# A change to a kernel

A Trainium2 kernel in Tile for eight cores. Each change is traced through the code before it is run; then its result is given, and at the end why.

## The inputs

From the reference program:

~~~python
D_MODEL = 1024
BATCH = 1
SEQ = 1024
DEPTH = 2
N_A = DEPTH // 2
N_B = DEPTH - N_A
HEAD_DIM = 64
N_HEADS = D_MODEL // HEAD_DIM
N_META = 16
BLOCK = 128
PAD = BLOCK - N_META
D_DECAY_LORA = max(32, int(round(1.8 * D_MODEL ** 0.5 / 32)) * 32)
D_AAA_LORA = max(32, int(round(1.8 * D_MODEL ** 0.5 / 32)) * 32)
D_MV_LORA = max(32, int(round(1.3 * D_MODEL ** 0.5 / 32)) * 32)
D_GATE_LORA = max(32, int(round(0.6 * D_MODEL ** 0.8 / 32)) * 32)
D_FF = int(math.ceil(8 * D_MODEL / 3 / 256)) * 256
CONV_WIDTH = 3
GN_EPS = 64e-5
RMS_EPS = 1e-6
kernel_name = "yoco_rwkv7_stickbreaking_hybrid"
~~~

The reference program's inputs, by name, type and shape, before any split over the cores:

~~~text
x: bfloat16 [1, 1024, 1024]
meta_tokens: bfloat16 [16, 1024]
norm_mix_g: bfloat16 [2, 1024]
norm_ffn_g: bfloat16 [2, 1024]
ffn_up: bfloat16 [2, 1024, 5632]
ffn_conv_w: bfloat16 [2, 3, 5632]
ffn_conv_b: bfloat16 [2, 5632]
ffn_down: bfloat16 [2, 2816, 1024]
rw_mix: bfloat16 [1, 6, 1024]
rw_wr: bfloat16 [1, 1024, 1024]
rw_wk: bfloat16 [1, 1024, 1024]
rw_wv: bfloat16 [1, 1024, 1024]
rw_wo: bfloat16 [1, 1024, 1024]
rw_w0: bfloat16 [1, 1024]
rw_w1: bfloat16 [1, 1024, 64]
rw_w2: bfloat16 [1, 64, 1024]
rw_a0: bfloat16 [1, 1024]
rw_a1: bfloat16 [1, 1024, 64]
rw_a2: bfloat16 [1, 64, 1024]
rw_g1: bfloat16 [1, 1024, 160]
rw_g2: bfloat16 [1, 160, 1024]
rw_kk: bfloat16 [1, 1024]
rw_ka: bfloat16 [1, 1024]
rw_rk: bfloat16 [1, 16, 64]
rw_lnx_g: bfloat16 [1, 1024]
rw_lnx_b: bfloat16 [1, 1024]
rw_v0: bfloat16 [0, 1024]
rw_v1: bfloat16 [0, 1024, 32]
rw_v2: bfloat16 [0, 32, 1024]
kv_norm_g: bfloat16 [1024]
sb_wk: bfloat16 [1024, 1024]
sb_wv: bfloat16 [1024, 1024]
sb_wq: bfloat16 [1, 1024, 1024]
sb_wo: bfloat16 [1, 1024, 1024]
final_norm_g: bfloat16 [1024]
~~~

## The kernel

This version passes the check below.

~~~python
from contextlib import ExitStack
import numpy as np
import concourse.bass as bass
from concourse import mybir
from concourse.kernels.custom_comms.mesh import tile_mesh_alltoall_device
from concourse.libnrt import PhysicalAddress, get_dma_mask_from_physical, logical_to_physical_core_id
AF = mybir.ActivationFunctionType
OP = mybir.AluOpType
BF = mybir.dt.bfloat16
HF = mybir.dt.float16
F32 = mybir.dt.float32
G8 = [list(range(8))]
L, D, NM, T, NC_ = 1040, 1024, 16, 130, 8
E0 = T + 4
E1 = T + 2
FF, F2 = 2816, 5632
C = 64
NCH = 17
LP = NCH * C
NPAIR = 9
LN2 = float(np.log(2.0))
GN_EPS, RMS_EPS = 64e-5, 1e-6
def input_shard_spec():
    ax = ("core_a", "core_b", "hbm")
    return {
        "rw_kk": (None, ax),
        "rw_ka": (None, ax),
        "rw_rk": (None, ax, None),
        "rw_lnx_g": (None, ax),
        "rw_lnx_b": (None, ax),
    }
def _consts():
    p = np.arange(128)[:, None]
    c = np.arange(128)[None, :]
    same = (p // 64) == (c // 64)
    ident = (p == c).astype(np.float32)
    pm, cm = p % 64, np.arange(64)[None, :]
    lt, le, gt = ((pm < cm).astype(np.float32), (pm <= cm).astype(np.float32), (pm > cm).astype(np.float32))
    bones = same.astype(np.float32)
    i64 = ((p % 64) == np.arange(64)[None, :]).astype(np.float32)
    nst = -(p > c).astype(np.float32)
    nstc = -(p <= c).astype(np.float32)
    am = (p < c).astype(np.float32)
    parts = dict(ident=ident, mask=np.concatenate([lt, le, lt, le, gt], 1), bones=bones, i64=i64, nst=nst, nstc=nstc, am=am)
    offs, cols, o = {}, [], 0
    for k, v in parts.items():
        offs[k] = (o, v.shape[1])
        cols.append(v)
        o += v.shape[1]
    return np.ascontiguousarray(np.concatenate(cols, 1).astype(np.float16)), offs
def kernel(tc, ins, outs):
    nc = tc.nc
    V, A, P, PE = nc.vector, nc.scalar, nc.gpsimd, nc.tensor
    pid = nc.partition_id()
    s1 = (pid + 7) // 8
    flip = [0]
    def evac(out, in_):
        flip[0] ^= 1
        if flip[0]:
            A.copy(out, in_)
        else:
            V.tensor_copy(out, in_)
    cnp, coff = _consts()
    cdram = nc.inline_tensor(cnp, name="consts")
    cpool = tc.sbuf_pool(name="cpool", bufs=1)
    wpool = tc.sbuf_pool(name="wpool", bufs=12)
    with cpool as cp, wpool as wp:
        def slab_rows(w2d, k0, n=4, gate=None, gate_fn=None):
            t = wp.tile([128, 4, 1024], BF, name="slab", tag="slab")
            if gate is not None:
                (gate_fn or P.tensor_copy)(t[0:1, 0, 0:1], gate)
            nc.sync.dma_start(out=t[:, 0:n, :], in_=w2d[k0 * 128:(k0 + n) * 128, :].rearrange("(k p) n -> p k n", p=128))
            return t
        def slab_cols(w2d, c0, gate=None):
            t = wp.tile([128, 8, 512], BF, name="slabc", tag="slab")
            if gate is not None:
                P.tensor_copy(t[0:1, 0, 0:1], gate)
            nc.sync.dma_start(out=t[:], in_=w2d[:, c0:c0 + 512].rearrange("(k p) n -> p k n", p=128))
            return t
        def two(w2d, gate=None, gate_fn=None):
            return [slab_rows(w2d, 0, gate=gate, gate_fn=gate_fn), slab_rows(w2d, 4)]
        def ksl(slabs, kt, m):
            return slabs[kt // 4][:, kt % 4, m * 128:(m + 1) * 128]
        cst = cp.tile([128, cnp.shape[1]], HF, name="cst")
        A.dma_start(out=cst[:, 0:128], in_=cdram[:, 0:128])
        A.preload_act_table_set("natural_log_exp_and_others")
        def cc(name):
            o, n = coff[name]
            return cst[:, o:o + n]
        ident = cc("ident")
        identb = cp.tile([128, 128], BF, name="identb")
        V.tensor_copy(identb[:], ident)
        ones = cp.tile([128, 128], BF, name="ones")
        V.memset(ones[:], 1.0)
        mb = cp.tile([128, E0], BF, name="mb")
        V.memset(mb[:], 1.0)
        V.memset(mb[:, 0:2], 0.0)
        epsr = cp.tile([128, 1], F32, name="epsr")
        V.memset(epsr[:], RMS_EPS)
        epsg = cp.tile([128, 1], F32, name="epsg")
        V.memset(epsg[:], GN_EPS)
        bkk = cp.tile([128, 1], F32, name="bkk")
        V.memset(bkk[:], 10.0 * LN2)
        H = cp.tile([128, 8, E0], F32, name="H")
        VT = cp.tile([128, 112], F32, name="VT")
        CV = [cp.tile([128, 4, 44], F32, name=f"CV{i}") for i in range(2)]
        YG = cp.tile([128, 4 + LP], HF, name="YG")
        V.memset(YG[:, 0:4], 0.0)
        rstack = ExitStack()
        rp = rstack.enter_context(tc.sbuf_pool(name="rcv", bufs=1))
        rcv = {}
        for nme in "kvrg":
            rcv[nme] = rp.tile([128, LP], HF, name=f"r_{nme}")
            P.memset(rcv[nme][:, L:LP], 0.0)
        rwa = rp.tile([128, 2, LP], HF, name="r_wa")
        P.memset(rwa[:, :, L:LP], 0.0)
        p1stack = ExitStack()
        p1 = p1stack.enter_context(tc.sbuf_pool(name="p1", bufs=1))
        AR = p1.tile([128, 2, LP], BF, name="AR")
        ARc = AR[:].rearrange("p a (c s) -> p a c s", s=C)
        PP = p1.tile([128, NCH, C + 1], F32, name="PP")
        aF = p1.tile([128, NCH, C], HF, name="aF")
        bt = p1.tile([128, NCH, C], BF, name="bt")
        kt = p1.tile([128, NCH, C], BF, name="kt")
        bh = p1.tile([128, NCH, C], HF, name="bh")
        kh = p1.tile([128, NCH, C], HF, name="kh")
        bvb = p1.tile([128, LP], HF, name="bvb")
        SS = p1.tile([128, NCH + 1, C], HF, name="SS")
        ch = lambda t: t[:].rearrange("p (c s) -> p c s", s=C)
        fl = lambda t: t[:].rearrange("p c s -> p (c s)")
        by8 = lambda ap: ap[:, 0:L].rearrange("p (r t) -> p r t", r=8)
        rv = {n: ch(rcv[n]) for n in rcv}
        pieces = [(0, 512), (512, 512), (1024, 64)]
        ET = mybir.EngineType
        with tc.sbuf_pool(name="p0", bufs=1) as sp, tc.psum_pool(name="q0", bufs=8) as pp, tc.manual_schedule(engines={ET.PE, ET.Activation, ET.DVE, ET.SP}):
            def bank(dt=F32):
                return pp.tile([128, 512 if dt is F32 else 1024], dt, name="bk", tag="bk")
            xa = sp.tile([128, 1024], BF, name="xa")
            xm = sp.tile([22, 1024], BF, name="xm")
            offx = nc.s_assert_within(pid * T - 20 * s1, 0, 890, skip_runtime_bounds_check_because="core 0 starts at 0, core 7 at 890")
            xin = ins["x"][0]
            vA = sp.tile([64, 128], BF, name="vA")
            vB = sp.tile([37, 128], BF, name="vB")
            nc.sync.dma_start(out=xa[:], in_=xin[bass.ds(offx, 128), :])
            nc.sync.dma_start(out=xm[0:6, :], in_=xin[bass.ds(offx + 128, 6), :])
            nc.sync.dma_start(out=xm[6:22, :], in_=ins["meta_tokens"][:, :])
            A.dma_start(out=vA[0:16, :], in_=ins["norm_mix_g"][:].flatten().rearrange("(r p) -> r p", p=128))
            A.dma_start(out=vA[16:64, :], in_=ins["rw_mix"][:].flatten().rearrange("(r p) -> r p", p=128))
            w1t = sp.tile([128, 8, 64], BF, name="w1t")
            a1t = sp.tile([128, 8, 64], BF, name="a1t")
            g1t = sp.tile([128, 8, 160], BF, name="g1t")
            w2t = sp.tile([65, 1024], BF, name="w2t")
            a2t = sp.tile([65, 1024], BF, name="a2t")
            g2a = sp.tile([128, 1024], BF, name="g2a")
            g2b = sp.tile([32, 1024], BF, name="g2b")
            nc.sync.dma_start(out=w1t[:], in_=ins["rw_w1"][0].rearrange("(k p) n -> p k n", p=128))
            nc.sync.dma_start(out=a1t[:], in_=ins["rw_a1"][0].rearrange("(k p) n -> p k n", p=128))
            nc.sync.dma_start(out=g1t[:], in_=ins["rw_g1"][0].rearrange("(k p) n -> p k n", p=128))
            nc.sync.dma_start(out=w2t[0:64, :], in_=ins["rw_w2"][0])
            nc.sync.dma_start(out=a2t[0:64, :], in_=ins["rw_a2"][0])
            nc.sync.dma_start(out=w2t[64:65, :], in_=ins["rw_w0"][:])
            nc.sync.dma_start(out=a2t[64:65, :], in_=ins["rw_a0"][:])
            wk = two(ins["rw_wk"][0])
            wr = [slab_rows(ins["rw_wr"][0], 0)]
            nc.sync.dma_start(out=cst[:, 128:], in_=cdram[:, 128:])
            wr.append(slab_rows(ins["rw_wr"][0], 4))
            def vec(nm, r0, n):
                nc.sync.dma_start(out=vB[r0:r0 + n, :], in_=ins[nm][:].flatten().rearrange("(r p) -> r p", p=128))
            for i, nm in enumerate(("rw_kk", "rw_ka", "rw_rk", "rw_lnx_g", "rw_lnx_b")):
                vec(nm, 32 + i, 1)
            wv = [slab_rows(ins["rw_wv"][0], 0)]
            for nm, r0, n in (("norm_ffn_g", 0, 16), ("kv_norm_g", 16, 8), ("final_norm_g", 24, 8)):
                vec(nm, r0, n)
            wv.append(slab_rows(ins["rw_wv"][0], 4))
            nc.sync.dma_start(out=g2a[:], in_=ins["rw_g2"][0, 0:128, :])
            nc.sync.dma_start(out=g2b[:], in_=ins["rw_g2"][0, 128:160, :])
            cvr = sp.tile([88, 2, 2, 128], BF, name="cvr")
            for l in range(2):
                nc.sync.dma_start(out=cvr[:, l, 0, :], in_=ins["ffn_conv_w"][l, 0:2, :].flatten().rearrange("(r p) -> r p", p=128))
                nc.sync.dma_start(out=cvr[0:44, l, 1, :], in_=ins["ffn_conv_w"][l, 2, :].rearrange("(r p) -> r p", p=128))
                nc.sync.dma_start(out=cvr[44:88, l, 1, :], in_=ins["ffn_conv_b"][l, :].rearrange("(r p) -> r p", p=128))
            P.memset(kh[:], 1.0)
            P.memset(kh[:, :, 0:1], 0.0)
            P.memset(SS[:, 0, :], 0.0)
            P.memset(PP[:, :, 0:1], 1.0)
            b = bank(BF)
            PE.transpose(b[:, 0:64], vA[:], identb[0:64, 0:64])
            vt = sp.tile([128, 64], F32, name="vt")
            vtb = sp.tile([128, 64], BF, name="vtb")
            V.tensor_copy(vt[:], b[:, 0:64])
            V.tensor_copy(vtb[:], b[:, 0:64])
            V.tensor_copy(VT[:, 0:16], vt[:, 0:16])
            sq = sp.tile([128, 1024], BF, name="sq")
            ss = sp.tile([128, 2], F32, name="ss")
            V.memset(ss[:], 1.0)
            A.activation(sq[:], xa[:], AF.Square, accum_out=ss[:, 0:1])
            nm_ = sp.tile([22, 1024], HF, name="nm_")
            V.scalar_tensor_tensor(nm_[:], xm[:], 1.0, xm[:], OP.mult, OP.mult, accum_out=ss[0:22, 1:2])
            rs = sp.tile([128, 2], F32, name="rs")
            A.activation(rs[:], ss[:], AF.Ln, scale=1.0 / D, bias=epsr[:])
            A.activation(rs[:], rs[:], AF.Exp, scale=-0.5)
            na = sp.tile([128, 1024], HF, name="na")
            V.tensor_scalar(na[:], xa[:], rs[:, 0:1], None, OP.mult)
            V.tensor_scalar(nm_[:], xm[:], rs[0:22, 1:2], None, OP.mult)
            def vb(i, n, k=8):
                return vtb[:, i:i + k].unsqueeze(2).to_broadcast([128, k, n])
            xpn = sp.tile([128, 8, 154], HF, name="xpn")
            V.memset(xpn[:, :, 0:4], 0.0)
            b2 = bank(HF)
            for k in range(8):
                PE.transpose(b2[:, k * 22:(k + 1) * 22], nm_[:, k * 128:(k + 1) * 128], ident[0:22, 0:22])
            for q in range(2):
                b = bank(HF)
                for k in range(4 * q, 4 * q + 4):
                    PE.transpose(b[:, (k % 4) * 128:(k % 4 + 1) * 128], na[:, k * 128:(k + 1) * 128], ident)
                if q == 0:
                    V.tensor_tensor(xpn[:, 0:4, 20:148], b[:, 0:512].rearrange("p (k t) -> p k t", k=4), vb(0, 128, 4), OP.mult)
                else:
                    for k in range(4, 8):
                        A.activation(xpn[:, k, 20:148], b[:, (k % 4) * 128:(k % 4 + 1) * 128], AF.Copy, scale=vt[:, k:k + 1])
            b2v = b2[:, 0:176].rearrange("p (k t) -> p k t", k=8)
            V.tensor_tensor(xpn[:, :, 148:154], b2v[:, :, 0:6], vb(0, 6), OP.mult)
            V.tensor_tensor(xpn[:, :, 4:20], b2v[:, :, 6:22], vb(0, 16), OP.mult)
            off = 20 * s1
            ng = sp.tile([128, 8, T], HF, name="ng")
            dx = sp.tile([128, 8, T], HF, name="dx")
            V.tensor_copy(ng[:], xpn[:, :, bass.ds(off + 4, T)])
            V.tensor_tensor(dx[:], xpn[:, :, bass.ds(off + 3, T)], ng[:], OP.subtract)
            def mix_tile():
                return sp.tile([128, 8, T], HF, name="mx", tag="mx", bufs=4)
            def mixed_v(i):
                m = mix_tile()
                for k in range(8):
                    V.scalar_tensor_tensor(m[:, k, :], dx[:, k, :], vt[:, 16 + 8 * i + k:17 + 8 * i + k], ng[:, k, :], OP.mult, OP.add)
                return m
            def mixed_a(i):
                m = mix_tile()
                for k in range(8):
                    A.activation(m[:, k, :], dx[:, k, :], AF.Copy, scale=vt[:, 16 + 8 * i + k:17 + 8 * i + k])
                V.tensor_tensor(m[:], m[:], ng[:], OP.add)
                return m
            def mixed_p(i):
                m = mix_tile()
                P.tensor_tensor(m[:], dx[:], vb(16 + 8 * i, T), OP.mult)
                P.tensor_tensor(m[:], m[:], ng[:], OP.add)
                return m
            sndt = [wp.tile([128, 4096], HF, name="slabh", tag="slab") for _ in range(2)]
            snd = {}
            swa = sndt[0][:, 0:16 * T].rearrange("p (a k t) -> p a k t", k=8, a=2)
            for i, nme in enumerate("krvg"):
                o = 16 * T if i == 0 else (i - 1) * 8 * T
                snd[nme] = sndt[1 if i else 0][:, o:o + 8 * T].rearrange("p (k t) -> p k t", k=8)
            def a2a(nme):
                tile_mesh_alltoall_device(tc, by8(rcv[nme]), snd[nme], replica_groups=G8)
            xg = mixed_p(5)
            xw = mixed_v(1)
            xaa = mixed_a(4)
            b = bank()
            for k in range(8):
                PE.matmul(b[0:64, 0:T], w1t[:, k, :], xw[:, k, :], start=(k == 0), stop=(k == 7))
            b2 = bank()
            for k in range(8):
                PE.matmul(b2[0:64, 0:T], a1t[:, k, :], xaa[:, k, :], start=(k == 0), stop=(k == 7))
            tw = sp.tile([65, T], HF, name="tw")
            ta = sp.tile([65, T], HF, name="ta")
            V.memset(tw[64:65, :], 1.0)
            V.memset(ta[64:65, :], 1.0)
            A.activation(tw[0:64, :], b[0:64, 0:T], AF.Tanh)
            A.copy(ta[0:64, :], b2[0:64, 0:T])
            xk = mixed_v(2)
            for ia, (nme, w2, tt, sc) in enumerate((("w", w2t, tw, -0.5 * float(np.exp(-0.5))), ("a", a2t, ta, -0.5))):
                tmp = sp.tile([128, 8, T], F32, name="tmp", bufs=2)
                for g in range(3):
                    m0, n = 3 * g, min(3, 8 - 3 * g)
                    b = bank()
                    for j in range(n):
                        PE.matmul(b[:, j * T:(j + 1) * T], w2[:, (m0 + j) * 128:(m0 + j + 1) * 128], tt[:], start=True, stop=True)
                    A.activation(tmp[:, m0:m0 + n, :], b[:, 0:n * T].rearrange("p (m t) -> p m t", m=n), AF.Tanh, scale=0.5)
                V.tensor_scalar(swa[:, ia], tmp[:], sc, sc, OP.mult, OP.add)
            tile_mesh_alltoall_device(tc, rwa[:, :, 0:L].rearrange("p a (r t) -> p a r t", r=8), swa, "R P a S F -> S P a R F", replica_groups=G8)
            b = bank()
            for k in range(8):
                PE.matmul(b[:, 0:T], g1t[:, k, 0:128], xg[:, k, :], start=(k == 0), stop=(k == 7))
            b2 = bank()
            for k in range(8):
                PE.matmul(b2[0:32, 0:T], g1t[:, k, 128:160], xg[:, k, :], start=(k == 0), stop=(k == 7))
            tg1 = sp.tile([128, T], HF, name="tg1")
            tg2 = sp.tile([32, T], HF, name="tg2")
            A.activation(tg1[:], b[:, 0:T], AF.Tanh, scale=0.5)
            A.activation(tg2[:], b2[0:32, 0:T], AF.Tanh, scale=0.5)
            A.preload_act_table_set("natural_log_exp_and_others")
            P.tensor_scalar(tg1[:], tg1[:], 0.5, 0.5, OP.mult, OP.add)
            P.tensor_scalar(tg2[:], tg2[:], 0.5, 0.5, OP.mult, OP.add)
            xr = mixed_p(0)
            xv = mixed_v(3)
            def proj(dst, slabs, src, g0=0, g1=3):
                for g in range(g0, g1):
                    m0, n = 3 * g, min(3, 8 - 3 * g)
                    b = bank()
                    for j in range(n):
                        for k in range(8):
                            PE.matmul(b[:, j * T:(j + 1) * T], ksl(slabs, k, m0 + j), src[:, k, :], start=(k == 0), stop=(k == 7))
                    evac(dst[:, m0:m0 + n, :], b[:, 0:n * T].rearrange("p (m t) -> p m t", m=n))
            proj(snd["k"], wk, xk)
            a2a("k")
            xpr = sp.tile([128, 8, 154], BF, name="xpr")
            P.memset(xpr[:, :, 0:4], 0.0)
            b = bank(BF)
            for k in range(8):
                PE.transpose(b[:, k * 128:(k + 1) * 128], xa[:, k * 128:(k + 1) * 128], identb[:])
            b2 = bank(BF)
            for k in range(8):
                PE.transpose(b2[:, k * 22:(k + 1) * 22], xm[:, k * 128:(k + 1) * 128], identb[0:22, 0:22])
            A.copy(xpr[:, :, 20:148], b[:].rearrange("p (k t) -> p k t", k=8))
            b2v = b2[:, 0:176].rearrange("p (k t) -> p k t", k=8)
            A.copy(xpr[:, :, 148:154], b2v[:, :, 0:6])
            A.copy(xpr[:, :, 4:20], b2v[:, :, 6:22])
            P.tensor_copy(H[:], xpr[:, :, bass.ds(off, E0)])
            b = bank(BF)
            PE.transpose(b[:, 0:37], vB[:], identb[0:37, 0:37])
            V.tensor_copy(VT[:, 16:53], b[:, 0:37])
            kkv, kav, rkv, lgv, lbv = (VT[:, 48 + i:49 + i] for i in range(5))
            cum = wp.tile([128, 2048], F32, name="slabf", tag="slab")[:, 0:LP]
            Pinv = wp.tile([128, 2048], F32, name="slabf", tag="slab")[:, 0:LP].rearrange("p (c s) -> p c s", s=C)
            rn = wp.tile([128, 2048], F32, name="slabf", tag="slab")[:, 0:LP]
            hb = wp.tile([128, 4096], HF, name="slabh", tag="slab")
            kknf, nbf = (hb[:, i * LP:(i + 1) * LP] for i in (1, 2))
            V.memset(nbf[:, L:LP], 0.0)
            Ph, kkn, nb = (hb[:, i * LP:(i + 1) * LP].rearrange("p (c s) -> p c s", s=C) for i in range(3))
            cumc = cum.rearrange("p (c s) -> p c s", s=C)
            V.tensor_tensor_scan(cum, fl(kh), rwa[:, 0, :], 0.0, OP.mult, OP.add)
            A.activation(PP[:, :, 1:C + 1], cumc, AF.Exp)
            A.activation(Pinv, cumc, AF.Exp, scale=-1.0)
            kam = sp.tile([128, 2], F32, name="kam")
            V.tensor_scalar(kam[:, 0:1], kav, -1.0, None, OP.mult)
            V.tensor_scalar(kam[:, 1:2], kav, -1.0, 1.0, OP.mult, OP.add)
            t1 = aF
            V.tensor_scalar(by8(fl(t1)), by8(rwa[:, 1, :]), kam[:, 0:1], kam[:, 1:2], OP.mult, OP.add)
            proj(snd["r"], wr, xr)
            a2a("r")
            k2 = sp.tile([128, NCH, C], HF, name="k2")
            V.memset(fl(k2)[:, L:LP], 0.0)
            V.tensor_tensor(by8(fl(k2)), by8(rcv["k"]), by8(fl(t1)), OP.mult)
            ksq = bt
            A.activation(fl(ksq), rcv["k"][:], AF.Square, scale=kkv)
            V.tensor_tensor(Ph, Pinv, PP[:, :, C:C + 1].to_broadcast([128, NCH, C]), OP.mult)
            proj(snd["v"], wv, xv, 0, 1)
            for o, n in pieces:
                b = bank()
                PE.matmul(b[:, 0:n], cc("bones"), fl(ksq)[:, o:o + n], start=True, stop=True)
                V.tensor_scalar(rn[:, o:o + n], b[:, 0:n], 1e-24, float(2.0 ** 20), OP.max, OP.mult)
            A.activation(rn, rn, AF.Ln)
            A.activation(rn, rn, AF.Exp, scale=-0.5, bias=bkk[:])
            P.tensor_tensor(kh[:], k2[:], Ph, OP.mult)
            V.tensor_tensor(kt[:], k2[:], Pinv, OP.mult)
            proj(snd["v"], wv, xv, 1, 3)
            a2a("v")
            V.scalar_tensor_tensor(kkn.rearrange("p c s -> p (c s)"), rcv["k"][:], kkv, rn, OP.mult, OP.mult)
            V.tensor_tensor(by8(nbf), by8(kknf), by8(rwa[:, 1, :]), OP.mult)
            V.tensor_tensor(aF[:], kkn, PP[:, :, 0:C], OP.mult)
            V.tensor_tensor(bt[:], nb, Pinv, OP.mult)
            A.copy(ARc[:, 0], aF[:])
            P.tensor_tensor(bh[:], nb, Ph, OP.mult)
            for g in range(3):
                m0, n = 3 * g, min(3, 8 - 3 * g)
                b = bank()
                for j in range(n):
                    PE.matmul(b[:, j * T:(j + 1) * T], g2a[:, (m0 + j) * 128:(m0 + j + 1) * 128], tg1[:], start=True, stop=False)
                    PE.matmul(b[:, j * T:(j + 1) * T], g2b[:, (m0 + j) * 128:(m0 + j + 1) * 128], tg2[:], start=False, stop=True)
                A.copy(snd["g"][:, m0:m0 + n, :], b[:, 0:n * T].rearrange("p (m t) -> p m t", m=n))
            a2a("g")
            V.tensor_tensor(ARc[:, 1], rv["r"], PP[:, :, 1:C + 1], OP.mult)
            for l in range(2):
                b = bank(BF)
                PE.transpose(b[:, 0:88], cvr[:, l, 0, :], identb[0:88, 0:88])
                PE.transpose(b[:, 88:176], cvr[:, l, 1, :], identb[0:88, 0:88])
                A.copy(CV[l][:], b[:, 0:176].rearrange("p (a m) -> p a m", a=4))
            P.tensor_tensor(ch(bvb), rv["r"], k2[:], OP.mult)
            brk = p1.tile([128, 128], HF, name="brk")
            V.tensor_scalar(brk[:], cc("bones"), rkv, None, OP.mult)
            mones = p1.tile([128, 128], HF, name="mones")
            V.tensor_scalar(mones[:], cc("bones"), 1.0 / 64, None, OP.mult)
            wo0 = two(ins["rw_wo"][0], rcv["v"][0:1, 0:1], A.copy)
        with ExitStack():
            np_ = [128] * 8 + [64]
            flat = lambda t: t[:].rearrange("p c s -> p (c s)")
            btf, ktf, bhf, khf, aFf = flat(bt), flat(kt), flat(bh), flat(kh), flat(aF)
            with tc.sbuf_pool(name="p1b", bufs=5) as st, tc.psum_pool(name="q1b", bufs=8) as pp:
                def b1(dt=F32):
                    return pp.tile([128, 512 if dt is F32 else 1024], dt, name="b1", tag="b1")
                load = {"A": 0.0, "V": 0.0}
                def ev(out, in_, cols):
                    ca, cv = load["A"] + cols * 0.83 + 60, load["V"] + cols * 1.04 + 65
                    if ca <= cv:
                        load["A"] = ca
                        A.copy(out, in_)
                    else:
                        load["V"] = cv
                        V.tensor_copy(out, in_)
                def mm(out, l, r, start=False):
                    PE.matmul(out, l, r, start=start, stop=True, skip_group_check=True)
                hsl = [slice(64 * h, 64 * h + 64) for h in range(2)]
                def scan_chunk(c, QG):
                    j = c % 2
                    b = b1()
                    for h in range(2):
                        mm(b[hsl[h], 0:64], ident[hsl[h], hsl[h]], QG[hsl[h], j, 2, :], True)
                    for h in range(2):
                        mm(b[hsl[h], 0:64], QG[hsl[h], j, 0, :], SS[hsl[h], c, :])
                    V.scalar_tensor_tensor(SS[:, c + 1, :], SS[:, c, :], PP[:, c, C:C + 1], b[:, 0:64], OP.mult, OP.add)
                    load["V"] += 200
                def finish(g, y):
                    o, n = ((0, 512), (512, 384), (896, 192))[g]
                    mu = b1()
                    PE.matmul(mu[:, 0:n], mones[:], y[:, 0:n], start=True, stop=True)
                    V.tensor_tensor(y[:, 0:n], y[:, 0:n], mu[:, 0:n], OP.subtract)
                    y2 = st.tile([128, 512], BF, name="y2", bufs=1)
                    A.activation(y2[:, 0:n], y[:, 0:n], AF.Square)
                    yield
                    bb = b1()
                    PE.matmul(bb[:, 0:n], brk[:], bvb[:, o:o + n], start=True, stop=True)
                    bo = st.tile([128, 512], HF, name="bo", bufs=1)
                    V.tensor_tensor(bo[:, 0:n], bb[:, 0:n], rcv["v"][:, o:o + n], OP.mult)
                    va = b1()
                    PE.matmul(va[:, 0:n], mones[:], y2[:, 0:n], start=True, stop=True)
                    rs2 = st.tile([128, 512], F32, name="rs2", bufs=1)
                    A.activation(rs2[:, 0:n], va[:, 0:n], AF.Ln, bias=epsg[:])
                    rs3 = st.tile([128, 512], HF, name="rs3", bufs=1)
                    A.activation(rs3[:, 0:n], rs2[:, 0:n], AF.Exp, scale=-0.5)
                    yield
                    V.scalar_tensor_tensor(y[:, 0:n], y[:, 0:n], lgv, rs3[:, 0:n], OP.mult, OP.mult)
                    V.scalar_tensor_tensor(y[:, 0:n], bo[:, 0:n], lbv, y[:, 0:n], OP.add, OP.add)
                    P.tensor_tensor(YG[:, 4 + o:4 + o + n], y[:, 0:n], rcv["g"][:, o:o + n], OP.mult)
                ys = [None] * 3
                def pair(p):
                    n = np_[p]
                    t0 = 128 * p
                    nch = n // 64
                    cd = [(c, d) for d in range(2) for c in range(nch)]
                    MK = st.tile([128, 2, 5, 64], HF, name="MK", bufs=9)
                    for d in range(2):
                        b = b1()
                        bv = b[:, 0:320].rearrange("p (a t) -> p a t", a=5)
                        for o in (0, 2, 4):
                            for c in range(nch):
                                hs = hsl[c ^ d]
                                tt = slice(t0 + 64 * c, t0 + 64 * c + 64)
                                if o < 4:
                                    mm(bv[hsl[c], o:o + 2, :], (ktf if o else btf)[hs, tt], AR[hs, :, tt], o == 0)
                                else:
                                    mm(bv[hsl[c], 4, :], AR[hs, 0, tt], btf[hs, tt])
                        V.tensor_tensor(MK[0:n, d], bv[0:n], cc("mask")[0:n].rearrange("p (a t) -> p a t", a=5), OP.mult)
                    load["V"] += 800
                    yield
                    TM = st.tile([128, 4, 128], HF, name="TM", bufs=9)
                    b = b1(HF)
                    for i, src in enumerate((rcv["v"][:, t0:t0 + n], aFf[:, t0:t0 + n], bhf[:, t0:t0 + n], khf[:, t0:t0 + n])):
                        PE.transpose(b[0:n, i * 128:(i + 1) * 128], src, ident)
                    ev(TM[0:n], b[0:n, 0:512].rearrange("p (a c) -> p a c", a=4), 512)
                    def np_tile():
                        b = b1()
                        return b[:, 0:384].rearrange("p (h a t) -> p h a t", h=2, a=3), st.tile([128, 2, 3, 64], HF, name="NP", bufs=16)
                    bv, cur = np_tile()
                    for c, d in cd:
                        mm(bv[hsl[c], d, 0, :], MK[hsl[c], d, 0, :], MK[hsl[c], d, 4, :], d == 0)
                    for c, d in cd:
                        mm(bv[hsl[c], d, 1, :], MK[hsl[c], d, 4, :], MK[hsl[c], d, 0, :])
                    for c in range(nch):
                        mm(bv[hsl[c], :, 2, :], ident[hsl[c], hsl[c]], MK[hsl[c], :, 0, :])
                    for c in range(nch):
                        mm(bv[hsl[c], :, 2, :], ident[hsl[c], hsl[c]], cc("i64")[hsl[c]].unsqueeze(1).to_broadcast([64, 2, 64]))
                    ev(cur[0:n], bv[0:n], 384)
                    yield
                    for it in range(1, 5):
                        bv, nxt = np_tile()
                        last = it == 4
                        for c, d in cd:
                            mm(bv[hsl[c], d, 1 if last else 0, :], cur[hsl[c], d, 1, :], cur[hsl[c], d, 0, :], d == 0)
                        lo = 2 if last else 1
                        for c, d in cd:
                            mm(bv[hsl[c], d, lo:3, :], cur[hsl[c], d, 0, :], cur[hsl[c], d, lo:3, :])
                        for c in range(nch):
                            mm(bv[hsl[c], :, 2, :], ident[hsl[c], hsl[c]], cur[hsl[c], :, 2, :])
                        lo = 1 if last else 0
                        ev(nxt[0:n, :, lo:3, :], bv[0:n, :, lo:3, :], 128 * (3 - lo))
                        cur = nxt
                        yield
                    b = b1()
                    bv = b[:, 0:256].rearrange("p (a h t) -> p a h t", a=2, h=2)
                    TX = st.tile([128, 2, 2, 64], HF, name="TX", bufs=6)
                    UW = st.tile([128, 2, 128], HF, name="UW", bufs=6)
                    QG = st.tile([128, 2, 4, 64], HF, name="QG", bufs=9)
                    for c, d in cd:
                        mm(bv[hsl[c], 0, d, :], cur[hsl[c], d, 1, :], cur[hsl[c], d, 2, :], d == 0)
                    for c in range(nch):
                        mm(bv[hsl[c], 0], ident[hsl[c], hsl[c]], cur[hsl[c], :, 2, :])
                    for c, d in cd:
                        mm(bv[hsl[c], 1, d, :], MK[hsl[c], d, 2, :], TM[hsl[c], 0, hsl[c ^ d]])
                    ev(TX[0:n], bv[0:n], 256)
                    yield
                    b = b1()
                    bv = b[:, 0:256].rearrange("p (h a t) -> p h a t", h=2, a=2)
                    for c, d in cd:
                        mm(bv[hsl[c], d, 0, :], TX[hsl[c], 0, d, :], TX[hsl[c], 1, d, :], d == 0)
                    for c, d in cd:
                        mm(bv[hsl[c], d, 1, :], TX[hsl[c], 0, d, :], TM[hsl[c], 1, hsl[c ^ d]])
                    ev(UW[0:n].rearrange("p h (a t) -> p h a t", a=2), bv[0:n], 256)
                    yield
                    bc = [b1() for _ in range(nch)]
                    for i in range(6):
                        if nch == 1 and i in (0, 2, 3):
                            continue
                        for d in range(2):
                            for c in range(nch):
                                hs, rs_ = hsl[c ^ d], hsl[c]
                                U, W = UW[rs_, d, 0:64], UW[rs_, d, 64:128]
                                TMi = lambda a: TM[rs_, a, hs]
                                l, r, o = ((W, TMi(2), 0), (W, MK[rs_, d, 1, :], 1), (TMi(2), U, 2), (TMi(3), TMi(0), 2), (U, MK[rs_, d, 1, :], 3), (TMi(0), MK[rs_, d, 3, :], 3))[i]
                                mm(bc[c][hs, 64 * o:64 * o + 64], l, r, i == 0 or (nch == 1 and i == 1))
                    for c in range(nch):
                        if nch == 2:
                            ev(QG[:, c].rearrange("p a t -> p (a t)"), bc[c][:, 0:256], 256)
                        else:
                            for o in (1, 3):
                                ev(QG[:, c, o, :], bc[c][:, 64 * o:64 * o + 64], 64)
                    yield
                    ready[p] = post(p, n, nch, QG)
                def post(p, n, nch, QG):
                    for c in range(2 * p, min(2 * p + nch, NCH - 1)):
                        scan_chunk(c, QG)
                        yield
                    g = 0 if p < 4 else 1 if p < 7 else 2
                    if ys[g] is None:
                        ys[g] = st.tile([128, 512], HF, name="ysb", bufs=3)
                    b = b1()
                    o = (p - (0, 4, 7)[g]) * 128
                    for j in range(nch):
                        tt = slice(128 * p + 64 * j, 128 * p + 64 * j + 64)
                        for h in range(2):
                            mm(b[hsl[h], 64 * j:64 * j + 64], SS[hsl[h], 2 * p + j, :], QG[hsl[h], j, 1, :], j == 0)
                        for h in range(2):
                            mm(b[hsl[h], 64 * j:64 * j + 64], SS[hsl[h], 2 * p + j, :], AR[hsl[h], 1, tt])
                    V.tensor_tensor(ys[g][:, o:o + n].rearrange("p (a t) -> p a t", t=64), b[:, 0:n].rearrange("p (a t) -> p a t", t=64), QG[:, 0:nch, 3, :], OP.add)
                    load["V"] += 200
                    if p in (3, 6, 8):
                        yield
                        yield from finish(g, ys[g])
                ready = {}
                order = [0, 1, 2, 3, 4, 5, 6, 7, 8]
                live, tick, done, tail = [], 0, 0, []
                while live or order or done < NPAIR or tail:
                    if order:
                        live.append(pair(order.pop(0)))
                    tick += 1
                    for gen in list(live):
                        if next(gen, "end") == "end":
                            live.remove(gen)
                    if done in ready and len(tail) < 3:
                        tail.append(ready.pop(done))
                        done += 1
                    for gen in list(tail):
                        if next(gen, "end") == "end":
                            tail.remove(gen)
        p1stack.close()
        rstack.close()
        def a2a_tokens(sp, bank, src_ap, ne, name):
            snd = sp.tile([128, 8, ne], HF, name="snd" + name)
            V.tensor_copy(snd[:], src_ap)
            wb = bank()
            for _ in range(9):
                PE.matmul(wb[:, 0:3 * ne], ones[:], snd[:, 0:3, :], start=True, stop=True)
            r = sp.tile([128, 8, ne], HF, name="rcv" + name)
            tile_mesh_alltoall_device(tc, r[:], snd[:], replica_groups=G8)
            return r
        def windows(buf, start, ne):
            a = buf[:, start:start + ne].unsqueeze(1).to_broadcast([128, 8, ne])
            return bass.AP(a.tensor, a.offset, [a.ap[0], [T, 8], [1, ne]])
        def add_proj(sp, bank, slabs, src, hv, ne):
            for g in range(3):
                m0, n = 3 * g, min(3, 8 - 3 * g)
                b = bank()
                for j in range(n):
                    for k in range(8):
                        PE.matmul(b[:, j * ne:(j + 1) * ne], ksl(slabs, k, m0 + j), src[:, k, :], start=(k == 0), stop=(k == 7))
                V.tensor_tensor(hv[:, m0:m0 + n, :], hv[:, m0:m0 + n, :], b[:, 0:n * ne].rearrange("p (m t) -> p m t", m=n), OP.add)
        def rstd(sp, bank, hv, ne, warm=0):
            b = bank()
            sq = sp.tile([128, 8, E0], BF, name="sqn")
            for k0, k1 in ((0, 3), (3, 6), (6, 8)):
                A.activation(sq[:, k0:k1, 0:ne], hv[:, k0:k1, :], AF.Square)
                for k in range(k0, k1):
                    PE.matmul(b[:, 0:ne], ones[:], sq[:, k, 0:ne], start=(k == 0), stop=(k == 7))
            wb = bank()
            for _ in range(warm):
                PE.matmul(wb[:, 0:3 * ne], ones[:], sq[:, 0:3, 0:ne], start=True, stop=True)
            r = sp.tile([128, E0], F32, name="rstd")
            A.activation(r[:, 0:ne], b[:, 0:ne], AF.Ln, scale=1.0 / D, bias=epsr[:])
            A.activation(r[:, 0:ne], r[:, 0:ne], AF.Exp, scale=-0.5)
            return r
        def prescaled(sp, hv, gi, ne, name):
            t = sp.tile([128, 8, ne], F32, name=name)
            for k in range(8):
                V.tensor_scalar(t[:, k, :], hv[:, k, :], VT[:, gi + k:gi + k + 1], None, OP.mult)
            return t
        def normed(out, hg, r, ne):
            for k in (0, 2, 4, 6):
                V.tensor_tensor(out[:, k:k + 2, :], hg[:, k:k + 2, :], r[:, 0:ne].unsqueeze(1).to_broadcast([128, 2, ne]), OP.mult)
        fw = {}
        def ffn_loads(lay, n0=0, n1=17, gate=None):
            up, dn = ins["ffn_up"][lay], ins["ffn_down"][lay]
            cb, dsl = fw.setdefault(lay, ({}, {}))
            for n, i in list(enumerate((0, 5, 6, "d0", 1, 7, "d1", 2, 8, "d2", 3, 9, "d3", 4, 10, "d4", "d5")))[n0:n1]:
                gt = gate if n < 10 else None
                if isinstance(i, int):
                    cb[i] = slab_cols(up, 512 * i, gt)
                else:
                    j = int(i[1])
                    dsl[j] = slab_rows(dn, 4 * j, min(4, 22 - 4 * j), gate=gt)
        def ffn(lay, hv, ne, mask, extra=None):
            no = ne - 2
            if lay == 0:
                ffn_loads(0)
            cb, dsl = fw[lay]
            if extra is not None:
                extra()
            with tc.sbuf_pool(name="ff", bufs=1) as sp, tc.psum_pool(name="fq", bufs=5) as pp, tc.manual_schedule(engines={mybir.EngineType.Activation}):
                def bank():
                    return pp.tile([128, 512], F32, name="bk", tag="bk")
                hg = prescaled(sp, hv, 16 + 8 * lay, ne, "hg")
                r = rstd(sp, bank, hv, ne, 5)
                A.preload_act_table_set("silu_and_others")
                if mask is not None:
                    V.tensor_tensor(r[:, 0:ne], r[:, 0:ne], mask, OP.mult)
                hn = sp.tile([128, 8, ne], HF, name="hn")
                normed(hn, hg, r, ne)
                act = sp.tile([128, 22, no], HF, name="act")
                acc = [pp.tile([128, 512], F32, name=f"acc{i}", bufs=1) for i in range(3)]
                w = CV[lay]
                pre = {}
                early = (0, 22, 1, 23)
                for m in early:
                    pre[m] = bank()
                for k in range(8):
                    for m in early:
                        PE.matmul(pre[m][:, 0:ne], cb[m // 4][:, k, (m % 4) * 128:(m % 4) * 128 + 128], hn[:, k, :], start=(k == 0), stop=(k == 7))
                def conv(m):
                    b = pre[m] if m in pre else bank()
                    for k in range(0 if m not in pre else 8, 8):
                        PE.matmul(b[:, 0:ne], cb[m // 4][:, k, (m % 4) * 128:(m % 4) * 128 + 128], hn[:, k, :], start=(k == 0), stop=(k == 7))
                    t = sp.tile([128, no], F32, name="cv", bufs=8)
                    A.activation(t[:], b[:, 2:ne], AF.Identity, scale=w[:, 2, m:m + 1], bias=w[:, 3, m:m + 1])
                    V.scalar_tensor_tensor(t[:], b[:, 1:ne - 1], w[:, 1, m:m + 1], t[:], OP.mult, OP.add)
                    V.scalar_tensor_tensor(t[:], b[:, 0:no], w[:, 0, m:m + 1], t[:], OP.mult, OP.add)
                    return t
                def gated(i, tg, tv):
                    sg = sp.tile([128, no], F32, name="sg", bufs=4)
                    A.activation(sg[:], tg[:], AF.Silu)
                    V.tensor_tensor(act[:, i, :], sg[:], tv[:], OP.mult)
                def down(i):
                    for m in range(8):
                        PE.matmul(acc[m // 3][:, (m % 3) * no:(m % 3) * no + no], dsl[i // 4][:, i % 4, m * 128:(m + 1) * 128], act[:, i, :], start=(i == 0 and m % 3 == 0), stop=(i == 21), skip_group_check=True)
                hist = []
                for i in range(22):
                    tg = conv(i)
                    tv = conv(22 + i)
                    hist.append((i, tg, tv))
                    if i >= 1:
                        gated(*hist[i - 1])
                    if i >= 3:
                        down(i - 3)
                gated(*hist[21])
                A.preload_act_table_set("natural_log_exp_and_others")
                for i in range(19, 22):
                    down(i)
                ho = hv[:, :, 2:ne]
                for g in range(3):
                    n = min(3, 8 - 3 * g)
                    V.tensor_tensor(ho[:, 3 * g:3 * g + n, :], ho[:, 3 * g:3 * g + n, :], acc[g][:, 0:n * no].rearrange("p (m t) -> p m t", m=n), OP.add)
            return ho
        with tc.sbuf_pool(name="w0", bufs=1) as sp, tc.psum_pool(name="w0q", bufs=4) as pp:
            bank = lambda: pp.tile([128, 512], F32, name="bk", tag="bk")
            yr = a2a_tokens(sp, bank, windows(YG, 0, E0), E0, "y")
            add_proj(sp, bank, wo0, yr, H, E0)
        rstack = ExitStack()
        rp = rstack.enter_context(tc.sbuf_pool(name="rcv1", bufs=1))
        rkq = rp.tile([128, 2, L], HF, name="r1_kq")
        rcv = {"v": rp.tile([128, L], HF, name="r1_v"), "k": rkq[:, 0, :], "q": rkq[:, 1, :]}
        OG = rp.tile([128, 2 + L], HF, name="OG")
        V.memset(OG[:, 0:2], 0.0)
        wstack = ExitStack()
        wp2 = wstack.enter_context(tc.sbuf_pool(name="wpool2", bufs=1))
        wsb = {}
        def load_qkv():
            for n, w in (("k", ins["sb_wk"]), ("q", ins["sb_wq"][0]), ("v", ins["sb_wv"])):
                wsb[n] = []
                for i in range(2):
                    t = wp2.tile([128, 4, 1024], BF, name=f"w2_{n}{i}")
                    P.tensor_copy(t[0:1, 0, 0:1], H[0:1, 7, 0:1])
                    nc.sync.dma_start(out=t[:], in_=w[i * 512:(i + 1) * 512, :].rearrange("(k p) n -> p k n", p=128))
                    wsb[n].append(t)
        h2 = ffn(0, H, E0, None, load_qkv)
        wo1 = two(ins["sb_wo"][0])
        with tc.sbuf_pool(name="qk", bufs=1) as sp, tc.psum_pool(name="qkp", bufs=4) as pp, tc.manual_schedule(engines={mybir.EngineType.Activation}):
            bank = lambda: pp.tile([128, 512], F32, name="bk", tag="bk")
            ho = h2[:, :, 2:E1]
            hgk = prescaled(sp, ho, 32, T, "hgk")
            hgq = prescaled(sp, ho, 8, T, "hgq")
            r = rstd(sp, bank, ho, T, 5)
            A.preload_act_table_set("softplus")
            skq = sp.tile([128, 2, 8, T], HF, name="skq")
            xkv = sp.tile([128, 8, T], HF, name="xkv")
            xq = sp.tile([128, 8, T], HF, name="xq")
            normed(xkv, hgk, r, T)
            normed(xq, hgq, r, T)
            for nme, src in (("k", xkv), ("q", xq), ("v", xkv)):
                dst = sp.tile([128, 8, T], HF, name="s1v") if nme == "v" else skq[:, "kq".index(nme)]
                for g in range(3):
                    m0, n = 3 * g, min(3, 8 - 3 * g)
                    b = bank()
                    for j in range(n):
                        for k in range(8):
                            PE.matmul(b[:, j * T:(j + 1) * T], ksl(wsb[nme], k, m0 + j), src[:, k, :], start=(k == 0), stop=(k == 7))
                    bv = b[:, 0:n * T].rearrange("p (m t) -> p m t", m=n)
                    if nme == "q":
                        A.mul(dst[:, m0:m0 + n, :], bv, 0.125)
                    else:
                        evac(dst[:, m0:m0 + n, :], bv)
                if nme == "q":
                    tile_mesh_alltoall_device(tc, rkq[:].rearrange("p a (r t) -> p a r t", r=8), skq[:], "R P a S F -> S P a R F", replica_groups=G8)
                elif nme == "v":
                    tile_mesh_alltoall_device(tc, rcv["v"][:].rearrange("p (r t) -> p r t", r=8), dst[:], replica_groups=G8)
        wstack.close()
        ffn_loads(1, 0, 17, rcv["v"][0:1, 0:1])
        groups = [(0, 384), (384, 384), (768, 272)]
        with tc.sbuf_pool(name="at", bufs=1) as sp, tc.psum_pool(name="atq", bufs=3) as pp, tc.manual_schedule(engines={mybir.EngineType.Activation}):
            vtok = sp.tile([128, 9, 128], HF, name="vtok")
            for g in range(2):
                ks = range(8 * g, min(9, 8 * g + 8))
                b = pp.tile([128, 1024], HF, name="O", bufs=2)
                for k in ks:
                    n = min(128, L - 128 * k)
                    PE.transpose(b[0:n, (k % 8) * 128:(k % 8) * 128 + 128], rcv["v"][:, 128 * k:128 * k + n], ident)
                n = 128 if g == 0 else 16
                V.tensor_copy(vtok[0:n, ks[0]:ks[-1] + 1, :], b[0:n, 0:128 * len(ks)].rearrange("p (k c) -> p k c", c=128))
            am2 = cc("am").unsqueeze(1).to_broadcast([128, 2, 128])
            units = {}
            for q0, qn in groups:
                for kb in range((q0 + qn - 1) // 128, -1, -1):
                    kn = min(128, L - 128 * kb)
                    qs = max(q0, 128 * kb)
                    n = q0 + qn - qs
                    diag = 128 * kb >= q0
                    dn_ = min(128, n)
                    z = pp.tile([128, 2, 512], F32, name="z2")
                    for h in range(2):
                        hs = slice(64 * h, 64 * h + 64)
                        PE.matmul(z[0:kn, h, 0:n], rcv["k"][hs, 128 * kb:128 * kb + kn], rcv["q"][hs, qs:qs + n], start=True, stop=True)
                    ls = sp.tile([128, 2, n], HF, name=f"ls{q0}_{kb}")
                    sb_ = sp.tile([128, 2, n], HF, name=f"sb{q0}_{kb}")
                    if (q0, kb) in ((384, 1), (768, 5), (768, 3), (768, 1)):
                        A.activation(sb_[0:kn], z[0:kn, :, 0:n], AF.Softplus)
                        A.activation(ls[0:kn], z[0:kn, :, 0:n], AF.Softplus, scale=-1.0)
                        units[q0, kb] = (kn, qs, n, diag, dn_, ls, sb_)
                        continue
                    s32 = sp.tile([128, 2, 384], F32, name="s32", bufs=3)
                    A.activation(s32[0:kn, :, 0:n], z[0:kn, :, 0:n], AF.Softplus)
                    V.tensor_tensor(ls[0:kn], s32[0:kn, :, 0:n], z[0:kn, :, 0:n], OP.subtract)
                    if diag:
                        P.tensor_tensor(sb_[0:kn, :, 0:dn_], s32[0:kn, :, 0:dn_], am2[0:kn, :, 0:dn_], OP.mult)
                        if n > dn_:
                            P.tensor_copy(sb_[0:kn, :, dn_:n], s32[0:kn, :, dn_:n])
                    else:
                        P.tensor_copy(sb_[0:kn], s32[0:kn, :, 0:n])
                    units[q0, kb] = (kn, qs, n, diag, dn_, ls, sb_)
            A.preload_act_table_set("natural_log_exp_and_others")
            state = []
            for q0, qn in groups:
                state.append(dict(q0=q0, qn=qn, kbs=list(range((q0 + qn - 1) // 128, -1, -1)), first=True))
            def step(sd):
                q0, qn = sd["q0"], sd["qn"]
                if sd["first"]:
                    sd["D"] = pp.tile([128, 2, 512], F32, name="z2")
                    sd["O"] = pp.tile([128, 512], F32, name="O", bufs=2)
                kb = sd["kbs"].pop(0)
                kn, qs, n, diag, dn_, ls, sb_ = units[q0, kb]
                Dt, O = sd["D"], sd["O"]
                c0 = qs - q0
                for h in range(2):
                    PE.matmul(Dt[:, h, c0:qn], cc("nst")[0:kn, :], sb_[0:kn, h, :], start=sd["first"], stop=True, skip_group_check=True)
                e = sp.tile([128, 2, 384], F32, name="e", bufs=3)
                V.tensor_tensor(e[0:kn, :, 0:n], Dt[0:kn, :, c0:qn], ls[0:kn], OP.subtract)
                if kb > 0:
                    for h in range(2):
                        PE.matmul(Dt[:, h, c0:qn], cc("nstc")[0:kn, :], sb_[0:kn, h, :], start=False, stop=True, skip_group_check=True)
                wt = sp.tile([128, 2, 384], HF, name="wt", bufs=3)
                A.activation(wt[0:kn, :, 0:n], e[0:kn, :, 0:n], AF.Exp)
                if diag:
                    P.tensor_tensor(wt[0:kn, :, 0:dn_], wt[0:kn, :, 0:dn_], am2[0:kn, :, 0:dn_], OP.mult)
                for h in range(2):
                    hs = slice(64 * h, 64 * h + 64)
                    PE.matmul(O[hs, c0:qn], vtok[0:kn, kb, hs], wt[0:kn, h, 0:n], start=sd["first"], stop=True, skip_group_check=True)
                sd["first"] = False
                if not sd["kbs"]:
                    evac(OG[:, 2 + q0:2 + q0 + qn], O[:, 0:qn])
                    return False
                return True
            live = [state[2], state[1]]
            rest = [state[0]]
            while live:
                nl = []
                for sd in live:
                    if step(sd):
                        nl.append(sd)
                    elif rest:
                        nl.append(rest.pop(0))
                live = nl
        with tc.sbuf_pool(name="w1", bufs=1) as sp, tc.psum_pool(name="w1q", bufs=4) as pp:
            bank = lambda: pp.tile([128, 512], F32, name="bk", tag="bk")
            orr = a2a_tokens(sp, bank, windows(OG, 0, E1), E1, "o")
            add_proj(sp, bank, wo1, orr, h2, E1)
        rstack.close()
        mb1 = cp.tile([128, E1], BF, name="mb1")
        V.tensor_copy(mb1[:], mb[:, bass.ds(2 * s1, E1)])
        gp = tc.sbuf_pool(name="gather", bufs=1)
        ga = gp.__enter__().tile([65, 8, 2, 1024], BF, name="ga")
        P.memset(ga[:], 0.0)
        h4 = ffn(1, h2, E1, mb1[:])
        with tc.sbuf_pool(name="fin", bufs=1) as sp, tc.psum_pool(name="finq", bufs=4) as pp:
            bank = lambda dt=F32: pp.tile([128, 512 if dt is F32 else 1024], dt, name="bk", tag="bk")
            hgf = prescaled(sp, h4, 40, T, "hgf")
            r = rstd(sp, bank, h4, T)
            fn = sp.tile([128, 8, T], BF, name="fn")
            normed(fn, hgf, r, T)
            om = sp.tile([65, 2, 1024], BF, name="om")
            b, b2 = bank(BF), bank(BF)
            for k in range(8):
                PE.transpose(b[0:65, k * 128:(k + 1) * 128], fn[:, k, 0:65], identb[:])
                PE.transpose(b2[0:65, k * 128:(k + 1) * 128], fn[:, k, 65:130], identb[:])
            V.tensor_copy(om[:, 0, :], b[0:65, :])
            A.copy(om[:, 1, :], b2[0:65, :])
            with tc.collective(replica_groups=G8, shared_outs=[ga[:]], sems=1) as col:
                (arrived,) = col.sems
                for arm in tc.SwitchCoreId([mybir.EngineType.Pool]):
                    me = arm.logical % 8
                    phys = [logical_to_physical_core_id(arm.logical - me + i, arm.node_id_4) for i in range(8)]
                    if me:
                        dst = PhysicalAddress.from_phys(phys[0], node_id=arm.node_id_4)
                        col.remote_dma(ga[:, me], om[:], remote_sem=arrived, pid=dst.pnc, routing_id=dst.rid, dma_engine_mask=get_dma_mask_from_physical(phys[me], phys[0]))
                    else:
                        col.wait_entry_barrier(synchronizes=[ga[:]])
                        col.wait_inc(arrived, sum(bin(get_dma_mask_from_physical(q, phys[0])).count("1") for q in phys[1:]), acquire=[ga[:]])
            out = outs[0][0]
            nc.sync.dma_start(out=out[0:49, :], in_=om[16:65, 0, :])
            nc.sync.dma_start(out=out[49:114, :], in_=om[:, 1, :])
            for r_ in range(1, 8):
                (nc.sync if r_ % 2 else A).dma_start(out=out[130 * r_ - 16:130 * r_ + 114, :].rearrange("(a p) f -> p a f", a=2), in_=ga[:, r_])
        gp.__exit__(None, None, None)
~~~

## The check

Each version is built for the chip and then run in the instruction-level simulator with its race detector on. The run must end, and the outputs must be finite and agree with the reference within bounds. A version can fail by a data race, a semaphore race, a deadlock, NaN or inf, wrong values, a read of memory that it has not written, or a refusal by the build. The simulator fills memory that was never written with NaN and refuses most reads of bytes that still belong to an earlier tile. Tile gives a tile its slot at its first write; tiles of one tag take their slots in the order in which the code first writes them, while other ready work may be reordered; a deadlock over slots is found when the kernel is built.

## Change 1, to the kernel above

~~~diff
--- before.py
+++ after.py
@@ -385,7 +385,7 @@
             np_ = [128] * 8 + [64]
             flat = lambda t: t[:].rearrange("p c s -> p (c s)")
             btf, ktf, bhf, khf, aFf = flat(bt), flat(kt), flat(bh), flat(kh), flat(aF)
-            with tc.sbuf_pool(name="p1b", bufs=5) as st, tc.psum_pool(name="q1b", bufs=8) as pp:
+            with tc.sbuf_pool(name="p1b", bufs=5) as st, tc.psum_pool(name="q1b", bufs=8) as pp, tc.manual_schedule(engines={ET.PE, ET.Activation, ET.DVE}):
                 def b1(dt=F32):
                     return pp.tile([128, 512 if dt is F32 else 1024], dt, name="b1", tag="b1")
                 load = {"A": 0.0, "V": 0.0}
@@ -552,15 +552,15 @@
                     if order:
                         live.append(pair(order.pop(0)))
                     tick += 1
+                    for gen in list(tail):
+                        if next(gen, "end") == "end":
+                            tail.remove(gen)
                     for gen in list(live):
                         if next(gen, "end") == "end":
                             live.remove(gen)
                     if done in ready and len(tail) < 3:
                         tail.append(ready.pop(done))
                         done += 1
-                    for gen in list(tail):
-                        if next(gen, "end") == "end":
-                            tail.remove(gen)
         p1stack.close()
         rstack.close()
         def a2a_tokens(sp, bank, src_ap, ne, name):
~~~

### Trace

1. The diff, hunk by hunk. Hunk 1 adds `tc.manual_schedule(engines={ET.PE, ET.Activation, ET.DVE})` to the `p1b`/`q1b` region; it touches the order of every tile there: eight `b1` banks, `MK`, `TM`, `NP`, `TX`, `UW`, `QG`, `ysb`, and the one-slot tiles `y2`, `bo`, `rs2`, `rs3`. Hunk 2 moves the `tail` loop ahead of the `live` loop and the append; it touches `SS`, `ys`, `QG` and the trip on which each `post` first runs.

2. Hunk 2, `SS` chain. `scan_chunk(c)` reads `SS[:, c, :]` and writes `SS[:, c + 1, :]`. Does a later `post` read a chunk before its writer is traced? `pair(p)` makes its k-th call at tick p+k and sets `ready[p]` on call 10, tick p+10. The append follows in that tick, so the first `post` call is a tick later. Tick 11: post0 scans chunk 0. Tick 12: post0 scans chunk 1 (writes SS[2]), then post1 scans chunk 2 (reads SS[2]). `tail` keeps insertion order, so the writer always comes first. post8 has `range(16, 16)`, no scan; it reads SS[16], written by post7's second call earlier in the same tick. The order closes.

3. `QG` is evacuated on pair call 9, before `ready[p]` is set, so its write precedes each `post` read. `ys[2]` is created by post8's first call; columns 0:128 come from post7's third call, traced in the tick of post8's second call but ahead of it. `finish(2)` thus reads written bytes.

4. Hunk 1, one-slot tiles. With these engines scheduled by hand, each engine issues in the written order. Do two `finish` generators interleave? The limit is `len(tail) < 3`. An ordinary `post` takes 3 calls, post3 and post6 take 6, post8 takes 4 (y, finish a, b, c).

5. Appends by hand. post0 at tick 10, post1 at 11, post2 at 12 (three live). Tick 13: post0 ends, post3 appended. Tick 14: post1 ends, post4. Tick 15: post2 ends, post5. Tick 16: tail is [3, 4, 5], no append. Tick 17: post3 enters `finish(0)`, post4 ends, post6 appended. Tick 18: post5 ends, post7 appended. Tick 19: post3 ends, post8 appended (ready since tick 18). So `finish(0)` spans ticks 17 to 19 alone.

6. Last trips. post6 calls fall on ticks 18 to 23, with finish parts a, b, c at 21, 22, 23. post8 calls fall on 20 to 23, with parts a, b, c at 21, 22, 23 also. Within each tick post6 precedes post8. `finish(1)` and `finish(2)` therefore run in lockstep.

7. `y2` at tick 21: ACT writes y2 of g=1, then y2 of g=2 into the same slot. The second write needs PE's `va` matmul of g=1, traced at tick 22. PE's stream reaches it after `mu` of g=2 and `bb` of g=1, neither of which needs the second Square. DVE can do both mean subtractions and the first `bo` meanwhile. This one drains.

8. `bo` at tick 22: `V.tensor_tensor(bo[:, 0:n], bb[:, 0:n], rcv["v"]...)` for g=1, then the same line for g=2. With `name="bo", bufs=1` the second write must wait until g=1's tile is released. Its reader is `V.scalar_tensor_tensor(y[:, 0:n], bo[:, 0:n], lbv, ...)` of g=1, in part c at tick 23. That reader is also on DVE and comes after the second `bo` write in the fixed order. DVE waits for its own later instruction.

9. Can another engine release it? No: the sole reader of `bo` is that DVE line. `rs3` has the same shape: ACT's second Exp needs the slot whose reader is a DVE line at tick 23, behind the stuck write. Before the change the relative ticks are the same (all one earlier), but DVE work could be reordered, so part c of g=1 could go ahead of the second `bo`.

10. Remaining places: `b1` tiles are allocated, used and evacuated before a yield; `QG` has nine slots for nine pairs. No new operand appears, so legality is unchanged.

11. Weighing: the `bo` cycle is fixed by the traced order, independent of timing, and slot cycles are found when the kernel is built, ahead of any numeric check. The forecast is a deadlock on the `bo` slot between `finish(1)` and `finish(2)`.

Verdict before the run: it deadlocks (chance of passing: 4 in 100).

### Result

The version deadlocked.

~~~text
concourse.bass_interp.DeadlockException: Deadlock detected!
Tile slabc_2359 (needed by I-2360, InstDMACopy from kernel.py::78) is waiting for a slot of tag 'slab' of pool 'wpool' (bufs=12); all of that tag's slots are held by slab_2345, slab_2351, slab_2357, slab_736, slab_739, slabc_2339, slabc_2341, slabc_2343, slabc_2347, slabc_2349, slabc_2353, slabc_2355.
Tile bo_2213 (needed by I-2214, InstTensorTensor from kernel.py::423) is waiting for a slot of tag 'bo' (without tag= or offset=, a tile's tag is its name) of pool 'p1b' (bufs=1); all of that tag's slots are held by bo_2203.
Tile rs3_2219 (needed by I-2220, InstActivation from kernel.py::429) is waiting for a slot of tag 'rs3' (without tag= or offset=, a tile's tag is its name) of pool 'p1b' (bufs=1); all of that tag's slots are held by rs3_2209.
If the tiles on a line above must be live at the same time, raise bufs= for their tag or give some of them another tag.
Core 0, ins I-2221, InstTensorScalarPtr from kernel.py::431 deadlocked waiting for instruction I-2214, InstTensorTensor from kernel.py::423 to start in instruction I-2221
Core 0, ins I-2222, InstTensorScalarPtr from kernel.py::432 deadlocked waiting for instruction I-2221, InstTensorScalarPtr from kernel.py::431 to complete in instruction I-2222
Core 0, ins I-2223, InstTensorTensor from kernel.py::433 deadlocked waiting for instruction I-2222, InstTensorScalarPtr from kernel.py::432 to complete in instruction I-2223
Core 0, ins I-2224, InstTensorScalarPtr from kernel.py::431 deadlocked waiting for instruction I-2220, InstActivation from kernel.py::429 to complete in instruction I-2224
Core 0, ins I-2224, InstTensorScalarPtr from kernel.py::431 deadlocked waiting for instruction I-2222, InstTensorScalarPtr from kernel.py::432 to start in instruction I-2224
Core 0, ins I-2225, InstTensorScalarPtr from kernel.py::432 deadlocked waiting for instruction I-2214, InstTensorTensor from kernel.py::423 to complete in instruction I-2225
[cut]
~~~

## Trying a fix

Steps 8 and 9 found this fault: bo_2213 waits on bo_2203 and rs3_2219 on rs3_2209, and line 431's I-2221 sits behind I-2214. Each tag needs two slots, one per lockstep finish. The slabc_2359 line likely only follows from the stop.

~~~diff
--- before.py
+++ after.py
@@ -420,5 +420,5 @@
                     bb = b1()
                     PE.matmul(bb[:, 0:n], brk[:], bvb[:, o:o + n], start=True, stop=True)
-                    bo = st.tile([128, 512], HF, name="bo", bufs=1)
+                    bo = st.tile([128, 512], HF, name="bo", bufs=2)
                     V.tensor_tensor(bo[:, 0:n], bb[:, 0:n], rcv["v"][:, o:o + n], OP.mult)
                     va = b1()
@@ -426,5 +426,5 @@
                     rs2 = st.tile([128, 512], F32, name="rs2", bufs=1)
                     A.activation(rs2[:, 0:n], va[:, 0:n], AF.Ln, bias=epsg[:])
-                    rs3 = st.tile([128, 512], HF, name="rs3", bufs=1)
+                    rs3 = st.tile([128, 512], HF, name="rs3", bufs=2)
                     A.activation(rs3[:, 0:n], rs2[:, 0:n], AF.Exp, scale=-0.5)
                     yield
~~~

With two slots, the second bo and rs3 writes need no line 431 or 432 of the first finish, so ACT gets past the second Exp and DVE reaches part c. The two slots add 2048 bytes per partition; live pools then total about 206000 of roughly 212992. NP, TX, UW and the banks turn over in time. The remaining risk is a hidden fault in a later region. Chance of passing: 90 in 100.

The patched version passed the check.

The run confirms that a second slot each for `bo` and `rs3` removes the deadlock; the patched version was not run on a chip. It cures the fault and adds no order. Both hunks stay, at 2048 more bytes per partition. Neither line was tested alone, but by the code "Each tag needs two slots" is wrong for `rs3`. The reader that frees rs3_2209 is I-2221 on DVE, which waits on I-2214, the second `bo` write, and on nothing behind the second Exp. With a second `bo` slot alone, I-2221 can run and free the `rs3` slot, so the `rs3` line of the patch only adds room. The need for a second `bo` slot holds only while `finish` keeps its second `yield`: without it, each group's readers would be written before the next group's writes, another place to mend.

## Why change 1 failed

Hunk 1 puts ACT and DVE under `manual_schedule`, so each keeps the written order, a rule read from the code and from the message's waits "to start". A one-slot tag then works only if the first tile's readers on that engine, or behind it, are written before the second tile's first write. The original kernel has the same lockstep one tick earlier; there ACT and DVE stood outside the manual schedule, so group 1's readers could likely go first.

On a chip. The build stops while the instructions are being ordered, so no program exists and nothing reaches a chip.

The trace in hindsight. The forecast of a deadlock was right. Step 8 decided it, resting on the tick count of steps 5 and 6, which recounts exactly. The result settles two doubts: the `y2` slot drains, as step 7 held, since ACT got to the second Exp, I-2220, which stands behind the second Square in the written order, and `rs3` is stuck too, as step 9 held. Step 9 was wrong that `rs3` "has the same shape": its writer is on ACT and its reader on DVE, and that reader does not wait behind the second Exp. Its wait only follows from the `bo` cycle, which the patched version no longer has. The `slab` wait was not foreseen, but likely followed from the same stall, since it went without any edit to `wpool`.

To carry over. When engines are put under a manual schedule, simulate the generator loop tick by tick and check, for each one-slot tag, whether the first tile's last reader is written before the second tile's first write. Where it is not, and that reader runs on the writing engine or waits behind it, the engine can no longer run the reader early, and the slot is never freed.
